# A change to a kernel

A Trainium2 kernel in raw Bass. Each change is traced through the code before it is run; then its result is given, and at the end why.

## The inputs

From the reference program:

~~~python
D_MODEL = 1024
BATCH = 1
SEQ = 256
DEPTH = 2
CHUNK = 64
N_A_LAYERS = DEPTH // 2
N_B_LAYERS = DEPTH - N_A_LAYERS
MIX_WIDTH = D_MODEL
MEM_TOKENS = 256
MEM_HEADS = 4
MEM_WIDTH = D_MODEL // 4
MEM_HEAD_DIM = MEM_WIDTH // MEM_HEADS
A_WIDTH = MIX_WIDTH - MEM_WIDTH
A_HEADS = 4
A_HEAD_DIM = A_WIDTH // A_HEADS
A_CONV = 4
B_HEAD_DIM = 64
B_HEADS = A_WIDTH // B_HEAD_DIM
B_WIDTH = B_HEADS * B_HEAD_DIM
BAND_CHUNKS = 9
BAND = BAND_CHUNKS * CHUNK
KV_PAD = BAND - CHUNK
MAX_REL = 128
REL_SIZE = MAX_REL + CHUNK
D_FF = ((8 * D_MODEL // 3 + 127) // 128) * 128
FFN_CONV = 3
A_IN = 4 * A_WIDTH + 2 * A_HEADS + MEM_WIDTH
B_IN = B_WIDTH + MEM_WIDTH
EPS = 1e-6
GRID_W = 64
CTX_LEN = 256
NA_HEADS = 8
NA_HEAD_DIM = 64
NA_WIDTH = NA_HEADS * NA_HEAD_DIM
NA_KH = 8
NA_KW = 16
HG_HEADS = 4
HG_KEY_DIM = 128
HG_VAL_DIM = 128
HG_KEY = HG_HEADS * HG_KEY_DIM
HG_VAL = HG_HEADS * HG_VAL_DIM
HG_CHUNK = 32
D_FF_2 = 2816
CONV_W = 3
N_EVEN = (DEPTH + 1) // 2
N_ODD = DEPTH // 2
def setup_inputs(seed=0):
    out = dict(first_inputs(seed))
    for name, value in second_inputs(seed + 1).items():
        if name != "x":
            out[name + "_2"] = value
    return out
def setup_inputs(seed=0):
    import zlib
    import numpy as np
    out = dict(_drawn_inputs(seed))
    spreads = {}
    factors = {'a_conv_b': 6.293,
     'ffn_conv_b': 3.687,
     'norm_mix_w_2': 4.556,
     'norm_ffn_w_2': 5.873,
     'na_rpb_2': 8.0,
     'hg_lb_logits_2': 8.0,
     'hg_norm_w_2': 8.0,
     'od_conv_b_2': 64.0,
     'ffn_conv_b_2': 8.0,
     'final_norm_w_2': 8.228}
    for name, (base, spread) in spreads.items():
        noise = np.random.default_rng([zlib.crc32(name.encode()), seed]).standard_normal(out[name].shape)
        drawn = base * np.exp(spread * noise) if base else spread * noise
        out[name] = __import__('jax').numpy.asarray(drawn.astype(out[name].dtype))
    for name, factor in factors.items():
        out[name] = (out[name] * factor).astype(out[name].dtype)
    return out
~~~

## The kernel

This version passes the check below. Parts that the changes do not touch are left out, as marked.

~~~python
import concourse.bass as bass
from concourse import mybir
from contextlib import ExitStack
FP = mybir.dt.float32
FR = mybir.dt.float32r
U32 = mybir.dt.uint32
ACT = mybir.ActivationFunctionType
ALU = mybir.AluOpType
AXX = mybir.AxisListType.X
P = 128
D = 1024
KB = D // P
T = 256
EPS = 1e-6
FF = 2816
NI = FF // 256
RING = 3
NEG = -1e30
MH, MD = 4, 192
BH = 12
HGH = 4
CH = 32
# ... lines 23 to 26 left out
def beside(order, prefix):
    out = []
    for n, name in enumerate(order):
        if name == "ada":
            out.append((f"{prefix}{order[:n].count(name)}", 1, "ada", None))
        elif name not in order[:n]:
            kind = "tm" if name[:-1] in ("kv_v", "a_v") else "fm"
            out.append((name, 1, kind, "lat2" if name.startswith("b_q") else "lat"))
    return out
STREAM = [
    ("mk0", 1, "fm", "ctx"), ("mv0", 1, "tm", "ctx"), ("mk1", 1, "fm", "ctx"), ("mv1", 1, "tm", "ctx"),
    ("a_qm", 1, "fm", "lat"), *beside(A_BESIDE, None), ("a_qk", 4, "fm", "lat"), ("a_o", 3, "fm", "lat"),
# ... lines 39 to 47 stand in the diff
class Job:
    def __init__(self, unit, kind, half, src, number, banked):
        self.unit, self.kind, self.half, self.src = unit, kind, half, src
        self.number, self.banked = number, banked
def plan():
    jobs, unit, number, banked, last, ada, seen, split = {}, 0, 0, 0, [], {}, 0, [0]
    for name, units, kind, src in STREAM:
# ... lines 55 to 66 left out
        jobs[name] = out
# ... lines 68 to 71 left out
        return ("g", "u")[u]
    return ("g", "u", "down")[(u - 2) % 3] if u < 3 * NI - 1 else "down"
# ... lines 74 to 79 stand in the diff
        if name == "ada":
            out[n] = ("ada", f"{prefix}{order[:n].count(name)}")
        else:
            out[n] = (order[:n].count(name), JOBS[name][0])
# ... lines 84 to 87 left out
for _n, _w in [("mix_g", 16), ("ffn_g", 16), ("kv_g", 8), ("fin_g", 8), ("mix_w2", 16), ("ffn_w2", 16),
               ("fin_w2", 8), ("a_conv", 60), ("a_head", 6), ("ffn_conv", 4 * NI * 8), ("od_conv", 32),
               ("ada_b", 96), ("hg_lb", 16), ("hg_w", 4), ("cc", 16), ("gate_b", 8)]:
    VECS[_n] = (_at, _w)
    _at += _w
# ... lines 93 to 99 stand in the diff
HCONS = {"m_f": (0, T), "m_b": (T, T), "scan_f": (512, 512), "scan_b": (1024, 512)}
def build(nc, io, out):
    JN = JOBS
    with ExitStack() as ctx:
        def sb(name, shape, dt=FP):
            return ctx.enter_context(nc.sbuf_tensor(name, shape, dt))
        def sem(name):
            return ctx.enter_context(nc.semaphore(name))
# ... lines 108 to 120 left out
        ones = sb("ones", [P, P])
        gw = sb("gw", [P, KB, 8])
        lb = sb("lb", [P, 4, 2, HGH])
        rs = sb("rs", [P, T])
        var = sb("var", [P, T])
# ... lines 126 to 130 left out
        def area(at, *shape):
            n = 1
            for s in shape:
                n *= s
            assert at + n <= arena_floats, (at, n)
            a = arena[:, at:at + n]
            if len(shape) == 1:
                return a
            if len(shape) == 2:
                return a.rearrange("p (a b) -> p a b", b=shape[1])
            return a.rearrange("p (a b c) -> p a b c", b=shape[1], c=shape[2])
# ... lines 142 to 147 left out
        s_am = [idle(1536, T), idle(1792, T)]
# ... lines 149 to 181 left out
        hf = [area(0, HGH, 512), area(2048, HGH, 512)]
        hv = area(4096, 4, 512)
        hq = area(6144, HGH, T)
        hg = area(7168, HGH, T)
# ... lines 186 to 188 left out
        s_q = [area(11264 + T * i, T) for i in range(2)]
        s_k = [area(11776 + T * i, T) for i in range(2)]
# ... lines 191 to 200 stand in the diff
        ogc = area(2048, 2, T)
        ocu = area(2560, 2, T)
        ocv = area(3072, 2, T)
        def vc(name, c=0, n=1):
            at = VECS[name][0] + c
            return vec[:, at:at + n]
        def cn(name):
            if name in HCONS:
                return idle(*HCONS[name])
            at, w = CONS[name]
            return con[:, at:at + w]
        def psum(name):
            return ctx.enter_context(nc.psum_tensor(name, [P, 512], FP))
        L = [psum("L0"), psum("L1")]
        Dn = [psum(f"D{i}") for i in range(4)]
        M0 = psum("M0")
        N0 = psum("N0")
        ident = cn("ident")
# ... lines 219 to 221 left out
        def tile(h, qb, q, k, w, v, mix, bufs, bias=None, nb=0, needs=None):
            pr = (h % 2) * 64
            return dict(w=w, pr=pr, qb=qb, mix=mix + h // 2, bias=bias, nb=nb, v=v, p=bufs[0], needs=needs,
                        t=bufs[1], q=q[pr:pr + 64, h // 2, qb * P:qb * P + P], k=k(slice(pr, pr + 64), h // 2, w))
        def memory_tiles(layer, q, bufs, needs):
            return [tile(h, qb, q, lambda p, c, w: mkv[p, layer, 0, c * T:c * T + w], T,
                         [mkv[:, layer, 1, kb * 256 + h * 64:kb * 256 + h * 64 + 64] for kb in range(2)],
                         6, bufs, needs=needs) for h in range(4) for qb in range(2)]
        T_A = memory_tiles(0, qm, (a_p, a_t), "a_qm")
        T_B = memory_tiles(1, bqm, (b_p, b_t), "b_qm") + \
            [tile(h, qb, bq, lambda p, c, w: bk[p, c, 0:w], P * (qb + 1),
# ... lines 233 to 239 stand in the diff
        NARROW = ([Dn[0], Dn[1]], [Dn[2]], [N0[:, 0:T], Dn[3][:, 0:T]])
        WIDE = ([Dn[0], Dn[1], L[1]], [Dn[2], Dn[3]], [N0[:, 0:T], L[0][:, 0:T]])
        ld = {n: sem(f"ld_{n}") for n in ("x", "mem", "vec", "con", "gate", "ctx", "band", "nbias", "hcons")}
        raw_full = [sem(f"raw_full{i}") for i in range(RING)]
        raw_used = [sem(f"raw_used{i}") for i in range(RING)]
        unit_hi = sem("unit_hi")
        job_done, job_evac = sem("job_done"), sem("job_evac")
        out_done = sem("out_done")
        dve_step, act_step = sem("dve_step"), sem("act_step")
        R = {n: sem(n) for n in (
            "ones_set", "cc_ready", "rows_clear", "ada_out", "ada_turned", "ctx_hi", "ctx_lo", "sq_done", "ss_done", "rv_done", "rs_done", "t_done",
            "h_hi_done", "h_lo_done", "x_ready", "mod_ready", "q_silu", "o_sig",
            "gate_tm", "gate_sum", "gate_T", "gate_in", "gate_e", "gate_l", "row_ready", "em_exp", "em_ready",
            "acol_T", "acol_ready", "ml_s", "ml_arg", "ml_e", "ml_mask", "ml_p", "ml_num", "ml_sq", "ml_ss",
            "ml_post", "ml_rv", "ml_rs", "ml_h", "mix_hi_done", "mix_lo_done", "ffn_act", "hdh_done", "hdl_done", "down_done",
# ... lines 255 to 262 left out
        def evacuated(name):
            j = JOBS[name][0]
            return j.banked
        def stored(name):
            return JOBS[name][-1].banked + 1
# ... lines 268 to 273 left out
        def _(sp):
# ... lines 275 to 282 left out
            for v in range(whole * RING, NU):
                sp.wait_ge(*used(v - RING))
                sp.dma_start(raw[v % RING][:], io["units"][v]).then_inc(raw_full[v % RING], 16)
# ... lines 286 to 290 left out
        def _(gp):
            def windows(ap, pattern):
                return bass.AP(tensor=ap.tensor, offset=ap.offset, ap=pattern)
            nc.gpsimd.memset(ones[:], 1.0).then_inc(R["ones_set"], 1)
            gp.wait_ge(ld["con"], 16)
            for h in range(MH):
                gp.wait_ge(R["ml_e"], h + 1)
                for c in (0, T):
                    nc.gpsimd.tensor_tensor(m_e[:, c:c + P], m_e[:, c:c + P], cn("causal"), ALU.mult) \
                        .then_inc(R["ml_mask"], 1)
            gp.wait_ge(R["rs_done"], 3)
            for h in range(BH):
                for qb in range(2):
                    w = P * (qb + 1)
                    gp.dma_start(band[:, h, P * qb:P * qb + w],
                                 windows(io["relx"][h, P * (1 - qb):256], [[1, P], [1, w]])) \
                        .then_inc(ld["band"], 16)
            gp.wait_ge(R["hdl_done"], 2 * NI)
            gp.dma_start(ctxx, io["ctx"]).then_inc(ld["ctx"], 16)
# ... lines 310 to 328 stand in the diff
                act.wait_ge(*used(j.unit))
                if copied[0]:
                    act.wait_ge(R["ada_turned"], copied[0])
                A.activation(ada_row[:], m_rows, ACT.Copy).then_inc(R["ada_out"], 1)
                copied[0] += 1
            def upto(v):
                while made[0] <= min(v, NU - 1):
                    if made[0] not in ADA_UNITS:
                        hi(made[0])
                    made[0] += 1
            def jobs(name, after=None):
                for n, j in enumerate(JOBS[name]):
                    upto(j.unit + 2)
                    if after:
                        act.wait_ge(job_evac, j.banked + 1)
                        after(n, j)
# ... lines 345 to 347 left out
            def root():
                stats[0] += 1
                act.wait_ge(R["rv_done"], stats[0])
                A.activation(rs[:], var[:], ACT.Sqrt).then_inc(R["rs_done"], 1)
# ... lines 352 to 356 left out
            def apply(shift=None, col=0, before=None):
                base = KB * applied[0]
                applied[0] += 1
                if before:
                    act.wait_ge(job_done, before)
                for k in range(KB):
                    act.wait_ge(R["t_done"], base + k + 1)
                    dst = h_hi[:, k, col:col + T]
# ... lines 365 to 370 left out
            def attention(tl, t0, g0, banks, beside={}, after={}):
                n = len(tl)
                SB_, PT_, OB = banks
                for i in range(n + 5):
                    if i < n:
# ... lines 376 to 379 left out
                        A.activation(a["p"][g % 3][:, 0:a["w"]], SB_[g % len(SB_)][:, 0:a["w"]], ACT.Exp,
                                     bias=small[g % 3][:, 0:1], accum_out=small[g % 3][:, 1:2]) \
# ... lines 382 to 394 left out
                    kind, j = beside.get(i, (None, None))
# ... lines 396 to 399 left out
                    kind, j = beside.get(i - 2, (None, None))
# ... lines 401 to 460 left out
            def q_silu(n, j):
                dst = (aq if n < 3 else ak)[:, 2 * (n % 3):2 * (n % 3) + 2, :]
                A.activation(dst, m_y[n % 2], ACT.Silu).then_inc(R["q_silu"], 1)
            def o_sig(n, j):
                dst = ao[:, 2 * n:2 * n + 2, :]
# ... lines 466 to 476 left out
            for h in range(MH + 1):
# ... lines 478 to 482 left out
                if h:
# ... lines 484 to 487 left out
                    A.activation(m_sq[:, 0, :], Dn[2][:, 0:T], ACT.Square).then_inc(R["ml_sq"], 1)
# ... lines 489 to 494 left out
            A.activation(m_v, m_v, ACT.Sqrt).then_inc(R["ml_rs"], 1)
# ... lines 496 to 516 left out
            stat(ctxx, lambda i: (ld["ctx"], 16))
            act.wait_ge(R["mod_ready"], 1)
# ... lines 519 to 538 stand in the diff
                s = e % 2
                if e < 2 * HGH:
                    act.wait_ge(R["hg_fg"], e + 1)
                    A.activation(s_b[s], s_fg[s], ACT.Ln).then_inc(R["hg_g"], 1)
                if 0 < e <= 2 * HGH:
# ... lines 544 to 546 left out
                    A.activation(s_kt.rearrange("p a b -> p (a b)"), Dn[1][:], ACT.Copy).then_inc(R["hg_kdt"], 1)
                    rows_out()
                if e < 2 * HGH:
# ... lines 550 to 552 left out
                    A.activation(s_q[s], s_b[s][:, 0:T], ACT.Exp).then_inc(R["hg_e"], 1)
                    A.activation(s_k[s], s_b[s][:, 0:T], ACT.Exp, scale=-1.0).then_inc(R["hg_e"], 1)
                    ends = s_b[s][:, CH - 1:T:CH] if s == 0 else s_b[s][:, 0:T:CH]
                    A.activation(s_dec[s][:], ends, ACT.Exp).then_inc(R["hg_e"], 1)
                    act.wait_ge(R["hg_bd"], e + 1)
                    A.activation(s_bd[s], s_bd[s], ACT.Exp).then_inc(R["hg_e"], 1)
                if 0 < e <= 2 * HGH:
# ... lines 560 to 569 stand in the diff
                    A.activation(rs[:], var[:], ACT.Sqrt).then_inc(R["hg_rs"], 1)
                    act.wait_ge(R["hg_h"], h + 1)
# ... lines 572 to 578 stand in the diff
            root()
            apply(lambda k: mod[:, 0, 24 + k, 0:1])
# ... lines 581 to 585 left out
            def o_round(n, j):
                if n % 2:
                    act.wait_ge(R["od_h"], n // 2 + 1)
                    A.activation(mix_hi[:, n - 1:n + 1, :], ocv, ACT.Copy).then_inc(R["mix_hi_done"], 1)
# ... lines 590 to 596 left out
        def _(dve):
            V = nc.vector
            steps, made, stats, applied, rounded = [0], [0], [0], [0], [0]
            def step(ins):
                ins.then_inc(dve_step, 1)
                steps[0] = steps[0] + 1
            def sync():
                dve.wait_ge(dve_step, steps[0])
            def lo(v):
                dve.wait_ge(unit_hi, SPLIT[v] + 1)
                V.tensor_tensor(wlo[v % RING][:], raw[v % RING][:], whi[v % RING][:].bitcast(FP), ALU.subtract) \
                    .then_inc(raw_used[v % RING], 1)
            def upto(v):
                while made[0] <= min(v, NU - 1):
                    if made[0] not in ADA_UNITS:
                        lo(made[0])
                    made[0] += 1
            def bank(j):
                return L[j.banked % 2]
            def jobs(name, evac, after={}):
                for n, j in enumerate(JOBS[name]):
                    upto(j.unit + 2)
                    dve.wait_ge(job_done, j.number + 1)
                    evac(n, j, bank(j)).then_inc(job_evac, 1)
                    if n in after:
                        after[n]()
            def pair(ap):
                return ap.rearrange("p (a b) -> p a b", b=T)
# ... lines 625 to 630 left out
            def apply(g, src=None, dst=None, shift=None, col=0, before=None, to_h=True):
                src = x if src is None else src
                dst = t if dst is None else dst
# ... lines 634 to 665 left out
            def attention(tl, t0, g0, mixbase, banks, beside={}, evac=None, after={}):
                n = len(tl)
                SB_, PT_, OB = banks
                for i in range(n + 4):
# ... lines 670 to 687 left out
                    kind, j = beside.get(i - 1, (None, None))
# ... lines 689 to 695 left out
            def residual(name, gate=None):
                def evac(n, j, b):
                    if gate is None:
                        dst = x[:, 2 * n:2 * n + 2, :]
# ... lines 700 to 704 left out
            def ffn(name, f, offsets, gate=None):
# ... lines 706 to 712 left out
                def tap(i, n):
                    def col(c):
# ... lines 715 to 759 left out
                for n in range(4):
# ... lines 761 to 767 left out
                    else:
                        for c in range(2):
                            dst = x[:, 2 * n + c, :]
# ... lines 771 to 849 left out
            def numerator(h):
                full, half, pr = pieces(h)
# ... lines 852 to 884 left out
            for h in range(MH):
                full, half, pr = pieces(h)
# ... lines 887 to 911 left out
            def mask_band():
                dve.wait_ge(ld["band"], 16 * 2 * BH)
                V.memset(band[64:128, :, 64:128], NEG).then_inc(R["bias_ready"], 1)
                V.memset(band[64:128, :, P + 192:P + 256], NEG).then_inc(R["bias_ready"], 1)
# ... lines 916 to 927 left out
            def modulation(layer, gains):
                dve.wait_ge(R["ada_turned"], 24 * (layer + 1))
                bias = vc("ada_b", 48 * layer, 48).unsqueeze(2).to_broadcast([P, 48, 2])
# ... lines 931 to 943 left out
            stat()
            apply(lambda k: gain[:, 0, k:k + 1], src=ctxx, shift=lambda k: mod[:, 0, k, 1:2], col=T)
# ... lines 946 to 957 stand in the diff
            step(V.tensor_tensor(lb[:, 0], lg[:, 0], lb[:, 2], ALU.subtract))
            V.tensor_tensor(lb[:, 1], lg[:, 1], lb[:, 2], ALU.subtract).then_inc(R["lb_in"], 1)
# ... lines 960 to 966 left out
            step(V.tensor_scalar(lb[:, 3], lb[:, 2], -1.0, 1.0, ALU.mult, ALU.add))
            step(V.memset(s_am[0], 0.0))
# ... lines 969 to 985 stand in the diff
                dve.wait_ge(R["hg_att"], e + 1)
# ... lines 987 to 1005 left out
            def states(e):
# ... lines 1007 to 1012 left out
                for a, b in zip(chunks[:-1], chunks[1:]):
# ... lines 1014 to 1017 left out
                    else:
                        step(ins)
# ... lines 1020 to 1030 stand in the diff
                if i < passes:
                    forget(i)
# ... lines 1033 to 1045 stand in the diff
                    dve.wait_ge(R["mix_hi_done"], MIX["B"] + h + 1)
                    V.tensor_tensor(mix_lo[:, 4 + h, :], hf[0][:, h, T:512], mix_hi[:, 4 + h, :].bitcast(FP),
                                    ALU.subtract).then_inc(R["mix_lo_done"], 1)
# ... lines 1049 to 1072 stand in the diff
            apply(lambda k: gain[:, 2, k:k + 1], shift=lambda k: mod[:, 0, 24 + k, 0:1])
            ffn("ffn2", 2, CENTRED3, lambda k: mod[:, 0, 40 + k, 0:1])
# ... lines 1075 to 1081 left out
            def short_conv(n):
                dve.wait_ge(job_evac, JOBS["o_cu"][2 * n + 1].banked + 1)
                at = VECS["od_conv"][0] + 8 * n
                if n:
                    dve.wait_ge(R["mix_lo_done"], MIX["na"] + n)
# ... lines 1087 to 1090 left out
                dve.wait_ge(R["mix_hi_done"], MIX["na"] + n + 1)
                V.tensor_tensor(mix_lo[:, 2 * n:2 * n + 2, :], ocv, mix_hi[:, 2 * n:2 * n + 2, :].bitcast(FP),
                                ALU.subtract).then_inc(R["mix_lo_done"], 1)
            for n, j in enumerate(JOBS["o_cu"]):
                upto(j.unit + 2)
                dve.wait_ge(job_done, j.number + 1)
                c_or_u(n, j, bank(j)).then_inc(job_evac, 1)
                dve.wait_ge(job_evac, j.banked + 1)
# ... lines 1099 to 1107 left out
        def _(pe):
            mm = nc.tensor.matmul
# ... lines 1110 to 1114 left out
            def job(j, first=False, h_base=None, mixed=None, parts=(0, 1)):
                s = j.unit % RING
                w = [r[s][:].rearrange("p (k n) -> p k n", n=256) for r in (whi, wlo)]
                rows = (mix_hi, mix_lo) if j.src == "mix" else (h_hi, h_lo)
                c0, cw = {"lat": (0, T), "lat2": (T, T), "mix": (0, T), "ctx": (T, T), "both": (0, 512)}[j.src]
                if 0 in parts:
                    pe.wait_ge(*used(j.unit))
                    if j.banked >= 2:
                        pe.wait_ge(job_evac, j.banked - 1)
                b = L[j.banked % 2]
                for part in (0,) if j.kind == "fm2" else parts:
                    for k in range(KB):
                        if first and part == 0 and h_base is not None:
                            pe.wait_ge(R["h_lo_done"], h_base + k + 1)
                        if first and part == 0 and mixed is not None:
                            pe.wait_ge(R["mix_lo_done"], mixed(k))
                        if j.kind in ("fm", "ffn"):
                            dst = b[:, part * T:part * T + T]
                            W = [q[:, k, part * P:part * P + P] for q in w]
                            H = [q[:, k, c0:c0 + cw] for q in rows]
                        elif j.kind == "fm2":
                            dst = b[:]
                            W = [q[:, k, j.half * P:j.half * P + P] for q in w]
                            H = [q[:, k, :] for q in rows]
                        else:
                            dst = b[:, part * 256:part * 256 + 256]
                            at = (c0 if j.kind == "tm" else j.half * T) + part * P
                            W = [q[:, k, at:at + P] for q in rows]
                            H = [q[:, k, :] for q in w]
                        ins = mm3(dst, W, H, k == 0, k == KB - 1)
                if 1 in parts:
                    ins.then_inc(job_done, 1)
            def jobs(name, fresh=False, after={}, mixed=None):
                for n, j in enumerate(JOBS[name]):
                    job(j, n == 0, h_in[0] if fresh else None, mixed)
                    if n == 0 and fresh:
                        h_in[0] += KB
                    if n in after:
                        after[n]()
            def turn(n):
                pe.wait_ge(R["ada_out"], n + 1)
# ... lines 1156 to 1163 stand in the diff
                for i in range(2):
                    for g in range(4):
                        k = 2 * g + i
                        ins = mm(m_rows[32 * g:32 * g + 2, :], sc[:, k, :], raw[v % RING][:, k * 256:k * 256 + 256],
                                 start=i == 0, stop=i == 1)
                ins.then_inc(raw_used[v % RING], 1)
# ... lines 1170 to 1179 left out
            def residual(name, mixed):
                if name == "e_out":
                    pe.wait_ge(R["mix_lo_done"], MIX["na"])
                jobs(name, after={1: lambda: sums(0), 2: lambda: sums(1)}, mixed=mixed)
                sums(2)
                sums(3)
# ... lines 1186 to 1191 stand in the diff
                        if g >= len(SB_):
# ... lines 1193 to 1208 stand in the diff
                        after[i]()
                    if 0 <= i - 2 < n:
# ... lines 1211 to 1218 left out
                    if i >= 3:
# ... lines 1220 to 1225 left out
                        dst = OB[(g0 + gg) % 2][pr:pr + 64, c:c + P]
# ... lines 1227 to 1230 left out
            def ffn(name, f):
                jl = JOBS[name]
                j0, u0, b0 = jl[0].number, jl[0].unit, jl[0].banked
                def chunk(r, i, which):
                    s = (u0 + r) % RING
                    pe.wait_ge(raw_used[s], i + ((u0 + r) // RING + 1))
                    pe.wait_ge(job_evac, i * 2 + (b0 + which - 1))
# ... lines 1238 to 1314 left out
            def scores(h):
                full, half, pr = pieces(h)
# ... lines 1317 to 1336 left out
            for h in range(MH):
                full, half, pr = pieces(h)
# ... lines 1339 to 1345 left out
                weighted(Dn[2][hp, T:512], lambda s: av[:, s, half * P + pr:half * P + pr + 64])
                weighted(Dn[3][:, 0:T], lambda s: ones[:, 0:P]).then_inc(R["ml_num"], 1)
# ... lines 1348 to 1355 stand in the diff
            jobs("kv_k0", fresh=True)
            jobs("b_qm", fresh=True)
# ... lines 1358 to 1360 left out
            ffn("ffn1", 1)
            stat()
# ... lines 1363 to 1377 stand in the diff
                for tb in range(2):
                    mm(Dn[0][:, tb * P:tb * P + P], s_k[d][:, tb * P:tb * P + P], s_q[d][:, tb * P:tb * P + P],
                       start=True, stop=True)
# ... lines 1381 to 1419 stand in the diff
            jobs("o_b", fresh=True)
            jobs("o_cu")
            residual("o_out", lambda k: MIX["na"] + k // 2 + 1)
            ffn("ffn3", 3)
def kernel(**inputs):
# ... lines 1425 to 1433 left out
    def units(w):
        n = w.shape[1] // 256
        return w.reshape(KB, P, n, 256).transpose(2, 1, 0, 3).reshape(n, P, 2048)
# ... lines 1437 to 1444 left out
    ev = [units(e[:, 512 * i:512 * i + 512]) for i in range(8)]
    oc, ou = units(o[:, D:2 * D]), units(o[:, 2 * D:])
    mem_kv = [units(a["mem_w_kv"][l]) for l in range(2)]
    ada = [units(a["ada_w_2"][l]) for l in range(2)]
# ... lines 1449 to 1454 left out
    stream = [
        mem_kv[0], mem_kv[1],
        units(wa[:, 3080:]), units(wa[:, 1536:2304]), units(wa[:, :1536]), units(wa[:, 2304:3072]), ada[0][:8],
        units(a["a_w_out"][0]),
# ... lines 1459 to 1465 stand in the diff
    ]
    def taps(w, b, order):
        return np.concatenate([cols(w[list(order)]).transpose(0, 2, 1), cols(b)[:, :, None]], axis=2)
# ... lines 1469 to 1486 left out
    same = (q // CH) == (k // CH)
# ... lines 1488 to 1495 left out
    cc = np.arange(64)[None, :]
    consts = {
        "ident": np.eye(P, dtype=f32), "flip": np.eye(P, dtype=f32)[::-1], "causal": (q <= k).astype(f32),
# ... lines 1499 to 1510 stand in the diff
        "units": np.concatenate(stream), "hcons": hcons, "relx": relx, "nax": nax,
    }
    nc = bacc.Bacc("TRN2", target_bir_lowering=False, num_devices=1)
    io = {}
    for n in arrays:
        arrays[n] = np.ascontiguousarray(arrays[n])
        io[n] = nc.dram_tensor(f"in_{n}", arrays[n].shape, FP, kind="ExternalInput").ap()
# ... lines 1518 to 1522 left out
~~~

## The check

Each version is built for the chip and then run in the instruction-level simulator with its race detector on. The run must end, and the outputs must be finite and agree with the reference within bounds. A version can fail by a data race, a semaphore race, a deadlock, NaN or inf, wrong values, a read of memory that it has not written, or a refusal by the build. The simulator fills memory that was never written with NaN and refuses most reads of bytes that still belong to an earlier tile.

## Change 1, to the kernel above

~~~diff
--- before.py
+++ after.py
@@ -39,9 +39,14 @@
     ("ada_a", 8, "ada", None), ("a_out", 4, "fm", "mix"), ("ffn0", 3 * NI, "ffn", "lat"),
     ("kv_k0", 1, "fm", "lat"), ("b_qm", 1, "fm", "lat2"), *beside(B_BESIDE, "ada_b"),
     ("b_out", 4, "fm", "mix"), ("ffn1", 3 * NI, "ffn", "lat"),
-    ("e_ff", 2, "fm2", "both"), ("e_fb", 2, "fm2", "both"), ("e_hi", 2, "tm2", "both"),
-    ("e_hq", 2, "fm", "lat"), ("e_hg", 2, "fm", "lat"), ("ada_h", 24, "ada", None),
-    ("e_nq", 2, "fm", "lat"), ("e_nk", 2, "fm2", "both"), ("e_nv", 2, "tm2", "both"),
+    ("e_ff0", 1, "fm2", "both"), ("e_fb0", 1, "fm2", "both"), ("e_hi0", 1, "tm2", "both"), ("e_hq0", 1, "fm", "lat"),
+    ("e_ff1", 1, "fm2", "both"), ("ada_h0", 3, "ada", None),
+    ("e_hg0", 1, "fm", "lat"), ("e_hq1", 1, "fm", "lat"), ("ada_h1", 3, "ada", None),
+    ("e_fb1", 1, "fm2", "both"), ("ada_h2", 3, "ada", None),
+    ("e_hi1", 1, "tm2", "both"), ("ada_h3", 3, "ada", None),
+    ("e_hg1", 1, "fm", "lat"), ("e_nk0", 1, "fm2", "both"), ("ada_h4", 6, "ada", None),
+    ("e_nk1", 1, "fm2", "both"), ("ada_h5", 6, "ada", None),
+    ("e_nq", 2, "fm", "lat"), ("e_nv", 2, "tm2", "both"),
     ("e_out", 4, "fm", "mix"), ("ffn2", 3 * NI, "ffn", "lat"),
     ("o_b", 4, "fm", "lat"), ("o_cu", 8, "fm", "lat"), ("o_out", 4, "fm", "mix"), ("ffn3", 3 * NI, "ffn", "lat"),
 ]
@@ -74,6 +79,12 @@
 JOBS, NU, LAST, ADA, SPLIT = plan()
 MODS = [(n, j) for n in ADA for j in JOBS[n]]
 ADA_UNITS = {j.unit for _, j in MODS}
+def prior_job(v):
+    same = [u for u in range(v % RING, v, RING) if u not in ADA_UNITS]
+    return LAST[same[-1]] if same else 0
+H_BESIDE = [JOBS["e_ff1"], JOBS["e_hg0"] + JOBS["e_hq1"], JOBS["e_fb1"], JOBS["e_hi1"],
+            [JOBS["e_hg1"][0], JOBS["e_nk0"][0]], [JOBS["e_nk0"][1]], [JOBS["e_nk1"][0]], [JOBS["e_nk1"][1]]]
+H_ADA = ADA["ada_h0"]
 def pieces_beside(order, prefix):
     out = {}
     for n, name in enumerate(order):
@@ -93,7 +104,7 @@
 NVEC = _at
 CONS = {}
 _at = 0
-for _n, _w in [("ident", 128), ("flip", 128), ("causal", 128), ("row4", 4), ("fold", 2), ("na", 64)]:
+for _n, _w in [("ident", 128), ("flip", 128), ("causal", 128), ("row4", 4), ("fold", 2)]:
     CONS[_n] = (_at, _w)
     _at += _w
 NCON = _at
@@ -191,10 +202,10 @@
         s_kt = area(12288, 4, P)
         s_st = area(12800, NCH, P)
         s_vb = area(13824, 2, 512)
-        nbias = area(0, 48, 64)
-        nq = area(3072, 4, T)
-        nk = area(4096, 4, 512)
-        nv = area(6144, 4, 512)
+        nk = [hf[0][:, 0, :], hf[1][:, 0, :], hf[0][:, 1, :], hf[1][:, 1, :]]
+        nv = hv
+        nq = hq
+        nbias = area(10752, 48, 64)
         n_p = [area(8192 + 512 * i, 512) for i in range(3)]
         n_t = [area(9728 + 512 * i, 512) for i in range(2)]
         ogb = area(0, KB, T)
@@ -233,7 +244,7 @@
                   [bv[:, kb, h * 64:h * 64 + 64] for kb in range(qb + 1)], 0, (b_p, b_t),
                   band[:, h, P * qb:P * qb + P * (qb + 1)], P * (qb + 1), f"b_q{h // 4}")
              for h in range(BH) for qb in range(2)]
-        T_N = [tile(h, qb, nq, lambda p, c, w: nk[p, c, 0:w], 512,
+        T_N = [tile(h, qb, nq, lambda p, c, w: nk[c][p, 0:w], 512,
                     [nv[:, kb, h * 64:h * 64 + 64] for kb in range(4)], 0, (n_p, n_t),
                     nbias[:, h * 6 + 2 - 2 * qb:h * 6 + 6 - 2 * qb, :].rearrange("p a b -> p (a b)"), T)
                for h in range(8) for qb in range(2)]
@@ -310,19 +321,15 @@
             gp.wait_ge(R["h_lo_done"], KB * 7)
             gp.dma_start(t[:].rearrange("p k n -> p (k n)")[:, 0:1536], io["hcons"]).then_inc(ld["hcons"], 16)
             gp.wait_ge(R["mix_lo_done"], MIX["hg"])
-            for half in range(2):
-                for h in range(8):
-                    gp.dma_start(nbias[64 - 64 * half:128 - 64 * half, 6 * h:6 * h + 6, :],
-                                 windows(io["nax"][h, 1 - half, 0:64], [[1, 64], [127, 6], [1, 64]])) \
-                        .then_inc(ld["nbias"], 16)
+            gp.dma_start(nbias, io["nax"]).then_inc(ld["nbias"], 16)
         @block.scalar
         def _(act):
             A = nc.scalar
             made, stats, applied, copied = [0], [0], [0], [0]
             def hi(v):
                 act.wait_ge(raw_full[v % RING], 16 * (v // RING + 1))
-                if v >= RING:
-                    act.wait_ge(job_done, LAST[v - RING])
+                if prior_job(v):
+                    act.wait_ge(job_done, prior_job(v))
                 A.activation(whi[v % RING][:], raw[v % RING][:], ACT.Copy).then_inc(unit_hi, 1)
             def rows_out():
                 name, j = MODS[copied[0]]
@@ -519,20 +526,16 @@
             apply(lambda k: mod[:, 0, k, 1:2], T)
             stat(x, lambda i: (R["t_done"], KB * 5 + 2 * i + 2))
             apply(lambda k: mod[:, 0, k, 0:1])
-            def f_sig(d):
-                def run(n, j):
-                    A.activation(hf[d][:, n, :], hf[d][:, n, :], ACT.Sigmoid).then_inc(R["hgf_sig"], 1)
-                return run
-            def hq_silu(dst):
-                def run(n, j):
-                    A.activation(dst[:, 2 * n:2 * n + 2, :], dst[:, 2 * n:2 * n + 2, :], ACT.Silu) \
-                        .then_inc(R["hgq_silu"], 1)
-                return run
-            jobs("e_ff", f_sig(0))
-            jobs("e_fb", f_sig(1))
-            jobs("e_hi")
-            jobs("e_hq", hq_silu(hq))
-            jobs("e_hg", hq_silu(hg))
+            def f_sig(d, h):
+                A.activation(hf[d][:, h, :], hf[d][:, h, :], ACT.Sigmoid).then_inc(R["hgf_sig"], 1)
+            def silu(a):
+                A.activation(a, a, ACT.Silu).then_inc(R["hgq_silu"], 1)
+            def of(name, half=0):
+                act.wait_ge(job_evac, JOBS[name][half].banked + 1)
+            jobs("e_ff0", lambda n, j: f_sig(0, n if j.half == 0 else 1))
+            jobs("e_fb0", lambda n, j: f_sig(1, n if j.half == 0 else 1))
+            jobs("e_hi0")
+            jobs("e_hq0", lambda n, j: silu(hq[:, 0:2, :]))
             act.wait_ge(R["lb_in"], 1)
             A.activation(lb[:, 0:2], lb[:, 0:2], ACT.Exp).then_inc(R["lb_exp"], 1)
             for e in range(2 * HGH + 2):
@@ -560,10 +563,29 @@
                     rows_out()
                 if e == 2 * HGH:
                     upto(JOBS["e_nq"][0].unit + 1)
+                if e < 2 * HGH:
+                    upto(H_BESIDE[e][-1].unit)
+                if e == 2:
+                    for h in (2, 3):
+                        of("e_ff1", h - 2)
+                        f_sig(0, h)
+                if e == 3:
+                    of("e_hg0")
+                    silu(hg[:, 0:2, :])
+                    of("e_hq1")
+                    silu(hq[:, 2:4, :])
+                if e == 4:
+                    for h in (2, 3):
+                        of("e_fb1", h - 2)
+                        f_sig(1, h)
+                if e == 6:
+                    of("e_hg1")
+                    silu(hg[:, 2:4, :])
                 if e >= 2 and e % 2 == 0:
                     h = e // 2 - 1
                     act.wait_ge(R["hg_o"], e)
-                    A.activation(hf[0][:, h, 0:T], L[h % 2][:, 0:T], ACT.Square).then_inc(R["hg_sq"], 1)
+                    A.activation(hf[1][:, h, 0:T], N0[:, 0:T], ACT.Copy).then_inc(R["hg_sq"], 1)
+                    A.activation(hf[0][:, h, 0:T], N0[:, 0:T], ACT.Square).then_inc(R["hg_sq"], 1)
                 if e >= 3 and e % 2 == 1:
                     h = (e - 3) // 2
                     act.wait_ge(R["hg_rv"], h + 1)
@@ -572,7 +594,6 @@
                     A.activation(mix_hi[:, 4 + h, :], hf[0][:, h, T:512], ACT.Copy).then_inc(R["mix_hi_done"], 1)
             rows_out()
             jobs("e_nq")
-            jobs("e_nk")
             jobs("e_nv")
             attention(T_N, len(T_A) + len(T_B), 10, WIDE)
             jobs("e_out", lambda n, j: square(x, n))
@@ -946,12 +967,10 @@
             stat()
             dve.wait_ge(R["h_lo_done"], rounded[0])
             apply(lambda k: gain[:, 1, k:k + 1], shift=lambda k: mod[:, 0, k, 0:1])
-            for d, name in ((0, "e_ff"), (1, "e_fb")):
+            for d, name in ((0, "e_ff0"), (1, "e_fb0")):
                 jobs(name, lambda n, j, b, d=d: V.tensor_copy(hf[d][:, n, :], b[:]))
-            jobs("e_hi", lambda n, j, b: V.tensor_copy(hv[:, 2 * (n % 2):2 * (n % 2) + 2, 256 * (n // 2):256 * (n // 2) + 256],
-                                                       pair(b[:])))
-            jobs("e_hq", lambda n, j, b: V.tensor_copy(hq[:, 2 * n:2 * n + 2, :], pair(b[:])))
-            jobs("e_hg", lambda n, j, b: V.tensor_copy(hg[:, 2 * n:2 * n + 2, :], pair(b[:])))
+            jobs("e_hi0", lambda n, j, b: V.tensor_copy(hv[:, 2 * n:2 * n + 2, 0:256], pair(b[:])))
+            jobs("e_hq0", lambda n, j, b: V.tensor_copy(hq[:, 0:2, :], pair(b[:])))
             lg = vc("hg_lb", 0, 16).rearrange("p (l d h) -> p l d h", l=2, d=2)
             step(V.tensor_tensor(lb[:, 2], lg[:, 0], lg[:, 1], ALU.max))
             sync()
@@ -969,17 +988,18 @@
             step(V.memset(s_am[1], 0.0))
             sync()
             dve.wait_ge(ld["hcons"], 16)
-            dve.wait_ge(R["hgf_sig"], 2 * HGH)
-            dve.wait_ge(R["hgq_silu"], 4)
             chunk_mask = [cn("m_f"), cn("m_b")]
             resets = [cn("scan_f"), cn("scan_b")]
             def values(h):
+                if h == 2:
+                    dve.wait_ge(job_evac, JOBS["e_hi1"][0].banked + 1)
                 for tb in range(2):
                     for c in range(4):
                         V.tensor_scalar(s_vb[:, tb, c * P:c * P + P], hv[:, tb, h * P:h * P + P],
                                         cn("row4")[:, c:c + 1], None, ALU.mult).then_inc(R["hg_vb"], 1)
             def forget(e):
                 h, d = e // 2, e % 2
+                dve.wait_ge(R["hgf_sig"], 4 * (h // 2) + 2 * d + h % 2 + 1)
                 V.tensor_scalar(s_fg[d], hf[d][:, h, :], lb[:, 3, d, h:h + 1], lb[:, 2, d, h:h + 1],
                                 ALU.mult, ALU.add).then_inc(R["hg_fg"], 1)
             def mask(e):
@@ -1020,11 +1040,23 @@
                         sync()
             def decayed(e):
                 h, d = e // 2, e % 2
+                dve.wait_ge(R["hgq_silu"], 1 if h < 2 else 3)
                 dve.wait_ge(R["hg_e"], 4 * e + 4)
                 sync()
                 step(V.tensor_tensor(s_q[d], s_q[d], hq[:, h, :], ALU.mult))
                 step(V.tensor_tensor(s_k[d], s_k[d], s_fg[d][:, 0:T], ALU.mult))
                 V.tensor_tensor(s_bd[d], s_bd[d], s_fg[d], ALU.mult).then_inc(R["hg_kd"], 1)
+            homes = {}
+            for n in range(2):
+                homes[JOBS["e_ff1"][n]], homes[JOBS["e_fb1"][n]] = hf[0][:, 2 + n, :], hf[1][:, 2 + n, :]
+                homes[JOBS["e_hi1"][n]] = hv[:, 2 * n:2 * n + 2, 256:512]
+                homes[JOBS["e_nk0"][n]], homes[JOBS["e_nk1"][n]] = nk[n], nk[2 + n]
+                homes[JOBS[f"e_hg{n}"][0]] = hg[:, 2 * n:2 * n + 2, :]
+            homes[JOBS["e_hq1"][0]] = hq[:, 2:4, :]
+            def store(j):
+                dve.wait_ge(job_done, j.number + 1)
+                b = bank(j)[:]
+                V.tensor_copy(homes[j], b if j.kind == "fm2" else pair(b)).then_inc(job_evac, 1)
             values(0)
             passes = 2 * HGH
             for i in range(passes + 3):
@@ -1033,13 +1065,16 @@
                 if i >= 4 and i % 2 == 0:
                     h = i // 2 - 2
                     dve.wait_ge(R["hg_rs"], h + 1)
-                    step(V.scalar_tensor_tensor(hf[1][:, h, 0:T], L[h % 2][:, 0:T], vc("hg_w", h), rs[:],
+                    dve.wait_ge(R["hgq_silu"], 2 if h < 2 else 4)
+                    step(V.scalar_tensor_tensor(hf[1][:, h, 0:T], hf[1][:, h, 0:T], vc("hg_w", h), rs[:],
                                                 ALU.mult, ALU.mult))
                     sync()
                     V.tensor_tensor(hf[0][:, h, T:512], hf[1][:, h, 0:T], hg[:, h, :], ALU.mult) \
                         .then_inc(R["hg_h"], 1)
                 if i < passes:
                     decays(i)
+                if 1 < i <= passes + 1 and len(H_BESIDE[i - 2]) == 2:
+                    store(H_BESIDE[i - 2][1])
                 if 0 < i <= passes:
                     mask(i - 1)
                 if i >= 4 and i % 2 == 0:
@@ -1049,24 +1084,24 @@
                 if i >= 3 and i % 2:
                     h = (i - 3) // 2
                     dve.wait_ge(R["hg_ss"], h + 1)
-                    step(V.tensor_scalar(var[:], N0[:, 0:T], 1.0 / P, EPS, ALU.mult, ALU.add))
+                    step(V.tensor_scalar(var[:], N0[:, T:512], 1.0 / P, EPS, ALU.mult, ALU.add))
                     sync()
                     V.reciprocal(var[:], var[:]).then_inc(R["hg_rv"], 1)
                 if 0 < i <= passes:
+                    store(H_BESIDE[i - 1][0])
                     states(i - 1)
                 if i < passes:
                     decayed(i)
+                    upto(H_BESIDE[i][-1].unit)
+                if i == passes:
+                    upto(JOBS["e_nq"][1].unit)
                 if i and i % 2 == 0 and i < passes:
                     values(i // 2)
             upto(JOBS["e_nq"][0].unit + 1)
             modulation(1, [(3, 8, 0, "mix_w2", KB), (4, 32, 0, "ffn_w2", KB)])
             jobs("e_nq", lambda n, j, b: V.tensor_scalar(nq[:, 2 * n:2 * n + 2, :], pair(b[:]), 0.125, None, ALU.mult))
-            jobs("e_nk", lambda n, j, b: V.tensor_copy(nk[:, n, :], b[:]))
             jobs("e_nv", lambda n, j, b: V.tensor_copy(nv[:, 2 * (n % 2):2 * (n % 2) + 2, 256 * (n // 2):256 * (n // 2) + 256],
                                                        pair(b[:])))
-            dve.wait_ge(ld["nbias"], 16 * 16)
-            V.tensor_tensor(nbias, nbias, cn("na").unsqueeze(1).to_broadcast([P, 48, 64]), ALU.add) \
-                .then_inc(R["bias_ready"], 1)
             attention(T_N, len(T_A) + len(T_B), 10, MIX["hg"], WIDE)
             residual("e_out", lambda k: mod[:, 0, 16 + k, 0:1])
             stat()
@@ -1156,8 +1191,8 @@
                 for c in range(2):
                     ins = mm(m_cols[:, 2 * n + c, :], ada_row[:, c * P:c * P + P], cn("fold"), start=True, stop=True)
                 ins.then_inc(R["ada_turned"], 1)
-            def modulate(name, u, first=False):
-                v, n = JOBS[name][u].unit, ADA[name] + u
+            def modulate(n, first=False):
+                v = MODS[n][1].unit
                 if not first:
                     turn(n - 1)
                 pe.wait_ge(raw_full[v % RING], 16 * (v // RING + 1))
@@ -1186,6 +1221,7 @@
             def attention(tl, t0, g0, mixbase, banks, beside={}, after={}):
                 n = len(tl)
                 SB_, PT_, OB = banks
+                wide = banks is WIDE
                 for i in range(n + 3):
                     if i < n:
                         a, g = tl[i], t0 + i
@@ -1193,16 +1229,16 @@
                             pe.wait_ge(R["at_exp"], g - len(SB_) + 1)
                         if a["needs"]:
                             pe.wait_ge(job_evac, stored(a["needs"]))
-                        if a["bias"] is not None:
+                        if a["bias"] is not None and not wide:
                             pe.wait_ge(R["bias_ready"], 2)
                         b = SB_[g % len(SB_)]
                         ins = mm(b[:, 0:a["w"]], a["q"], a["k"], start=True, stop=a["bias"] is None)
                         if a["bias"] is not None:
-                            ins = mm(b[:, 0:a["nb"]], cn("flip"), a["bias"], start=False, stop=True)
+                            ins = mm(b[:, 0:a["nb"]], ident if wide else cn("flip"), a["bias"], start=False, stop=True)
                         ins.then_inc(R["at_sc"], 1)
                     kind, j = beside.get(i, (None, None))
                     if kind == "ada":
-                        modulate(j, 0, j.endswith("_b0"))
+                        modulate(ADA[j], j.endswith("_b0"))
                     elif kind is not None:
                         job(j, parts=(kind,))
                     if i in after:
@@ -1348,8 +1384,8 @@
                 pe.wait_ge(R["ml_sq"], 2 * h + 2)
                 mm(N0[:, 0:T], ones[:, 0:P], m_sq[:, 0, :], start=True, stop=False)
                 mm(N0[:, 0:T], ones[hp, 0:P], m_sq[hp, 1, :], start=False, stop=True).then_inc(R["ml_ss"], 1)
-                modulate("ada_a", 2 * h, h == 0)
-                modulate("ada_a", 2 * h + 1)
+                modulate(2 * h, h == 0)
+                modulate(2 * h + 1)
             turn(7)
             residual("a_out", lambda k: MIX["memA"] + (k // 3 + 1 if k < 6 else 0))
             ffn("ffn0", 0)
@@ -1363,15 +1399,14 @@
             stat()
             h_in[0] += KB
             pe.wait_ge(R["mod_ready"], 1)
-            jobs("e_ff", fresh=True)
-            jobs("e_fb")
-            jobs("e_hi")
-            jobs("e_hq")
-            jobs("e_hg")
-            pe.wait_ge(job_evac, evacuated("e_nq"))
+            jobs("e_ff0", fresh=True)
+            jobs("e_fb0")
+            jobs("e_hi0")
+            jobs("e_hq0")
+            pe.wait_ge(job_evac, stored("e_hi0"))
             def head_sums(h):
-                pe.wait_ge(R["hg_sq"], h + 1)
-                mm(N0[:, 0:T], ones[:, 0:P], hf[0][:, h, 0:T], start=True, stop=True).then_inc(R["hg_ss"], 1)
+                pe.wait_ge(R["hg_sq"], 2 * h + 2)
+                mm(N0[:, T:512], ones[:, 0:P], hf[0][:, h, 0:T], start=True, stop=True).then_inc(R["hg_ss"], 1)
             for e in range(2 * HGH):
                 h, d = e // 2, e % 2
                 pe.wait_ge(R["hg_kd"], e + 1)
@@ -1381,39 +1416,44 @@
                 for b in range(4):
                     ins = nc.tensor.transpose(Dn[1][:, b * P:b * P + P], s_bd[d][:, b * P:b * P + P], ident)
                 ins.then_inc(R["hg_att"], 1)
-                modulate("ada_h", 3 * e, e == 0)
+                modulate(H_ADA + 3 * e, e == 0)
+                job(H_BESIDE[e][0])
                 if d == 0 and h:
                     head_sums(h - 1)
                 pe.wait_ge(R["hg_kdt"], e + 1)
                 if d == 0:
                     pe.wait_ge(R["hg_vb"], 8 * h + 8)
+                if e == 4:
+                    pe.wait_ge(job_evac, stored("e_hi1"))
                 for tb in range(2):
                     mm(Dn[1][:, 0:P], s_kt[:, 2 + tb, :], hv[:, 2 + tb, h * P:h * P + P], start=tb == 0,
                        stop=tb == 1)
                 for tb in range(2):
                     ins = mm(Dn[2 + tb][:], s_kt[:, tb, :], s_vb[:, tb, :], start=True, stop=True)
                 ins.then_inc(R["hg_u"], 1)
-                modulate("ada_h", 3 * e + 1)
+                modulate(H_ADA + 3 * e + 1)
+                if len(H_BESIDE[e]) == 2:
+                    job(H_BESIDE[e][1])
                 pe.wait_ge(R["hg_am"], e + 1)
                 pe.wait_ge(R["hg_st"], e + 1)
-                if d == 0 and h >= 2:
-                    pe.wait_ge(R["hg_h"], h - 1)
+                if d == 0 and h:
+                    pe.wait_ge(R["hg_sq"], 2 * h)
                 for tb in range(2):
-                    mm(L[h % 2][:, tb * P:tb * P + P], hv[:, tb, h * P:h * P + P], s_am[d][:, tb * P:tb * P + P],
+                    mm(N0[:, tb * P:tb * P + P], hv[:, tb, h * P:h * P + P], s_am[d][:, tb * P:tb * P + P],
                        start=d == 0 and tb == 0, stop=False, skip_group_check=True)
                 for c in range(NCH):
-                    ins = mm(L[h % 2][:, c * CH:c * CH + CH], s_st[:, c, :], s_q[d][:, c * CH:c * CH + CH],
+                    ins = mm(N0[:, c * CH:c * CH + CH], s_st[:, c, :], s_q[d][:, c * CH:c * CH + CH],
                              start=False, stop=d == 1 and c == NCH - 1, skip_group_check=True)
                 ins.then_inc(R["hg_o"], 1)
-                modulate("ada_h", 3 * e + 2)
+                modulate(H_ADA + 3 * e + 2)
+            job(JOBS["e_nq"][0])
             head_sums(HGH - 1)
             turn(47)
+            job(JOBS["e_nq"][1])
+            jobs("e_nv")
             pe.wait_ge(R["mix_lo_done"], MIX["hg"])
-            jobs("e_nq")
-            jobs("e_nk")
-            jobs("e_nv")
             pe.wait_ge(job_evac, evacuated("e_out"))
-            pe.wait_ge(R["bias_ready"], 3)
+            pe.wait_ge(ld["nbias"], 16)
             attention(T_N, len(T_A) + len(T_B), 10, MIX["hg"], WIDE)
             residual("e_out", lambda k: MIX["hg"] + min(k + 1, 4))
             ffn("ffn2", 2)
@@ -1459,7 +1499,9 @@
         ffn_units(up[0][:, FF:], up[0][:, :FF], a["ffn_w_down"][0]),
         np.stack([kv[0], bw[3]] + [by_name[n] for n in dict.fromkeys(side)]), units(a["b_w_out"][0]),
         ffn_units(up[1][:, FF:], up[1][:, :FF], a["ffn_w_down"][1]),
-        ev[4], ev[5], ev[6], ev[3], ev[7], ada[1], ev[0], ev[1], ev[2], units(a["ev_w_out_2"][0]),
+        ev[4][:1], ev[5][:1], ev[6][:1], ev[3][:1], ev[4][1:], ada[1][:3], ev[7][:1], ev[3][1:], ada[1][3:6],
+        ev[5][1:], ada[1][6:9], ev[6][1:], ada[1][9:12], ev[7][1:], ev[1][:1], ada[1][12:18], ev[1][1:], ada[1][18:],
+        ev[0], ev[2], units(a["ev_w_out_2"][0]),
         ffn_units(up2[0][:, :FF], up2[0][:, FF:], a["ffn_w_down_2"][0]),
         units(o[:, :D]), np.stack([oc, ou], 1).reshape(8, P, 2048), units(a["od_w_out_2"][0]),
         ffn_units(up2[1][:, :FF], up2[1][:, FF:], a["ffn_w_down_2"][1]),
@@ -1499,12 +1541,14 @@
         "m_f": np.tile((same & (q <= k)).astype(f32), (1, 2)), "m_b": np.tile((same & (q >= k)).astype(f32), (1, 2)),
         "scan_f": scan_f, "scan_b": scan_b, "row4": (i[:, None] // CH == np.arange(4)[None]).astype(f32),
         "fold": (i[:, None] % 32 == np.arange(2)[None]).astype(f32),
-        "na": np.where((cc >= start) & (cc < start + 16), 0, NEG).astype(f32)[::-1],
     }
     cons = np.concatenate([consts[n] for n in CONS], axis=1)
     hcons = np.concatenate([consts[n] for n in HCONS], axis=1)
     relx = np.pad(a["b_rel_bias"][0][:, ::-1], ((0, 0), (127, 193)), mode="edge")
-    nax = np.pad(a["na_rpb_2"][0][:, 4:11, :], ((0, 0), (0, 0), (48, 48)))
+    rpb = np.pad(a["na_rpb_2"][0][:, 4:11, :], ((0, 0), (0, 0), (48, 48)))
+    row, col = (1 - i // 64)[:, None, None] + np.arange(6)[None, :, None], (63 - c[:, None, None]) + cc[None]
+    inside = ((cc >= start) & (cc < start + 16))[:, None, None, :]
+    nax = np.where(inside, rpb[:, row, col].transpose(1, 0, 2, 3), f32(NEG)).reshape(P, 48, 64)
     arrays = {
         "x": rows(a["x"][0]), "mem": rows(a["mem"][0]), "ctx": rows(a["ctx_2"][0]),
         "vecs": vecs, "cons": cons, "gate": wa[:, 3072:3080].reshape(KB, P, 8).transpose(1, 0, 2),
~~~

### Trace

1. Inventory, in diff order.
- STREAM: the `e_*` units are split and interleaved with `ada_h0..h5`.
- `prior_job`, `H_BESIDE`, `H_ADA` are new.
- CONS loses `na`.
- `nk` aliases rows of `hf`, `nv` is `hv`, `nq` is `hq`, and `nbias` moves to 10752. `T_N` follows.
- GpSimd: one nbias DMA.
- ACT: `hi` waits on `prior_job`. Sigmoid and silu move partly into the loop. N0 is copied and squared.
- DVE: first units only before the loop, `store(j)` inside it, finer `hgf_sig`/`hgq_silu` waits, var from N0[:, T:512].
- PE: `modulate(n)`, jobs inside the loop, o in N0[:, 0:T], sums in N0[:, T:512], `ident` for the wide bias.
- Host: stream order, and `nax` prebuilt.

2. Host order against STREAM. Relative units: ff0 0, fb0 1, hi0 2, hq0 3, ff1 4, ada 5-7, hg0 8, hq1 9, ada 10-12, fb1 13, ada 14-16, hi1 17, ada 18-20, hg1 21, nk0 22, ada 23-28, nk1 29, ada 30-35, nq 36-37, nv 38-39. The host list `ev[4][:1], ev[5][:1], ev[6][:1], ev[3][:1], ev[4][1:], ada[1][:3], ev[7][:1] ...` is the same sequence. `MODS[H_ADA + 3e + k]` walks the 24 ada units in order.

3. Can `hi(v)` overwrite whi under a reader? An ada unit never touches whi, so the last non-ada unit in the slot is the reader. Unit 13 (slot 1) waits on unit 4, unit 29 on 17, unit 37 on 22. (The offset of these numbers mod 3 is not visible. Another offset keeps the differences and so the same pairs.) wlo follows through `unit_hi`.

4. Can the raw ring stall? Unit v needs v-3 used.
- e=1: hi(9) needs unit 6 used, modulate 1 in PE e=0.
- e=2: 13 needs 10, the modulate at the start of e=1.
- e=3: 17 needs 14, the start of e=2, and 16 needs lo(13), DVE end of i=2.
- e=4: 22 needs 19, the middle of e=3.
- e=6: 29 needs 26, the start of e=5.
- e=8: 37 needs 34, the middle of e=7, whose row turn is served by `rows_out` printed before this `upto`.
Each supplier is earlier in the pipeline. DVE calls `upto` after `decayed(i)`, whose `hg_e` increments ACT makes before its own `upto`.

5. PSUM L banks. Is each evacuated two jobs back? `H[e][0]` needs `H[e-1][0]`, stored at i=e before `decayed(e)`. `H[e][1]` needs `H[e-1][1]`, stored at i=e+1 after `decays(e+1)` and before `mask(e)`. `decays(e+1)` needs the Ln at the head of ACT e+1, not the end of PE e. For the single entries, e=6 needs `H[4][1]` (i=6), e=7 needs `H[5][0]` (i=6), nq[0] needs `H[6][0]` (i=7), nq[1] needs `H[7][0]` (i=8). DVE stores run in bank order: H[i-2][1], then H[i-1][0].

6. Do the ACT waits close a cycle? e=2 wants ff1[1], stored at i=2. e=3 wants hg0 (i=2) and hq1 (i=3, after decays(3)). e=4 wants fb1[1] (i=4). e=6 wants hg1 (i=5). At e=3 the odd block waits `hg_h` 1, from DVE i=4. That needs forget(4) with `hgf_sig` 5, given at ACT e=2, and `hgq_silu` 2, given earlier in e=3. No cycle appears.

7. Counts. `hgf_sig`: ff0 1-2, fb0 3-4, ff1 5-6, fb1 7-8. The formula gives e=0:1, 1:3, 2:2, 3:4, 4:5, 5:7, 6:6, 7:8, all matching. `hgq_silu`: hq0 1, hg0 2, hq1 3, hg1 4. `decayed` wants 1 or 3, the gate multiply 2 or 4.

8. hv. `values(2)` at i=4 waits for e_hi1[0], stored earlier in i=4. PE at e=4 waits `stored("e_hi1")`, which DVE gives at i=5 after decays(5). decays(5) needs forget(5), with `hgf_sig` 7 from ACT e=4, and Ln(5). Neither needs `hg_u` of e=4.

9. N0 accumulation: can `head_sums` start=True clear the bits of an open o group? PSUM bits clear over the whole bank and written quadrants, as the Trainium skill's PSUM page states. `head_sums(h-1)` runs at d=0 before o(h) opens and after `hg_sq` 2h, when o(h-1) is closed and read. None falls between d=0 and d=1. The o group's one start=True clears the bank, and tb=1 overwrites.

10. N0 bank conflict? That page also makes PE write against another engine's access to one bank and quadrant an error, even at disjoint columns.
- ACT reads o at e=2h+2. PE's next N0 write waits `hg_sq` 2h+2, which counts both Copy and Square.
- DVE reads N0[:, T:512] at i=3 after `hg_ss`, then `sync()`, then `states(2)`. PE's o at e=2 waits `hg_st` 3, after that read.
- i=5 and i=7 repeat this. At i=9 PE writes only L and the turn's columns until `mix_lo_done` MIX["hg"].
- The placement of m_cols and m_rows is left out. B's attention already reads N0 on other engines beside modulates, which points to another bank.

11. hf overwritten by nk. nk[0] = hf[0] row 0 is stored at i=6. Head 0's square is read by PE (DVE saw `hg_ss` at i=3), and mix_hi and mix_lo are finished at i=4. nk[1] is stored at i=6, its last DVE read at i=4. nk[2] is stored at i=7, head 1 finishing at i=6. nk[3] is stored at i=8, its last read at i=6. ACT's copy into hf[1][:, h, 0:T] follows forget(2h+1), already waited as `hg_fg`.

12. nq over hq: evacuation follows the loop, so `decayed` is past. nv over hv: its jobs follow PE's hv reads, and matmuls complete in order. nbias spans 10752..13824, ending where s_vb begins and starting where n_t ends. It covers scan scratch, but its DMA waits `mix_lo_done` MIX["hg"], after every head. PE waits `ld["nbias"]` 16, a single DMA's full count.

13. nax values. Before, partition 127-q held rpb[h, 1-half+j, 63-c+col], turned by `flip`. Now row i holds `(1 - i // 64) + j` and `63 - c + cc`, used with `ident`. Row maximum is 6 of 7, column maximum 126 of 127. The result is (128, 8, 6, 64), reshaped to 48. The shape of `c` is in a left-out line; `c[:, None, None]` fits a 1-D c. The mask is no longer reversed, as `ident` requires.

14. Tail. PE runs nq[0] (hi/lo at e=8, i=8), head_sums(3), and turn(47), fed by ACT's last `rows_out` after `hg_h` 4. That needs DVE i=10, which needs ACT's Sqrt at e=9 and, through it, the sums. Then nq[1], then nv, which needs nq evacuated after `modulation(1)` sees 48 turns. All are ordered without a cycle.

15. Weighing. No fault was found. The riskiest new access is DVE's read of N0[:, T:512] while o shares the bank. It is closed by `pe.wait_ge(R["hg_st"], e + 1)`, raised only after the synced read. What remains is in left-out lines: the psum aliases and the shape of `c`. The forecast is that the version passes.

Verdict before the run: it passes the check (chance of passing: 86 in 100).

### Result

The version passed the check. It also gave the right result on a Trainium2 chip.

## Why change 1 passed

A near version deadlocked:

~~~text
DeadlockException: Deadlock detected!
simulate(): machine quiescent with 9 timeline(s) still parked — deadlock:
  Core 0: DVE waits for PE, PE waits for DVE.
  The program has branches, so an instruction said to be still to come may never run.
  Core 0: DVE is stuck at I-3269 (TensorScalarPtr, kernel.py:1087): hg_ss (Sem194) is 3 and must be >= 4. PE I-9207 (Matmult, kernel.py:1407) would add 1, but comes 49 instructions after I-9157, where PE is stuck.
[cut]
~~~

From that version to this one:

~~~diff
--- before.py
+++ after.py
@@ -1094,4 +1094,6 @@
                     decayed(i)
                     upto(H_BESIDE[i][-1].unit)
+                if i == passes:
+                    upto(JOBS["e_nq"][1].unit)
                 if i and i % 2 == 0 and i < passes:
                     values(i // 2)
~~~

The easiest place to break is the end of the loop. PE issues `job(JOBS["e_nq"][0])` before `head_sums(HGH - 1)`, and that job waits `pe.wait_ge(*used(j.unit))`. DVE's last in-loop split before that point goes only to `e_nk1`'s unit. Its next one, `upto(JOBS["e_nq"][0].unit + 1)`, comes after the loop. `if i == passes:` with `upto(JOBS["e_nq"][1].unit)` splits both `e_nq` units at i=8, before DVE needs the last sums at i=9.

The near version lacks exactly those two lines. Its message has DVE stuck with `hg_ss` at 3, needing 4. That is the i=9 wait, h=3, `dve.wait_ge(R["hg_ss"], h + 1)`. The missing increment is a PE Matmult 49 instructions after the one where PE is parked, which fits PE standing at the start of the `e_nq` job ahead of `head_sums(3)`. The part of the message shown does not print PE's semaphore; it is likely the `e_nq` unit's wlo count. DVE would raise it only after the loop, so each waits for the other.

The deciding rule comes from the code and the message: a queue runs in order, so a producer's split must precede its own wait on anything that the consumer issues later.

The trace in hindsight. The forecast was right. Step 14 holds the deciding order, "nq[0] (hi/lo at e=8, i=8), head_sums(3)", and step 4 shows that those splits can run: unit 37 needs unit 34 used, the middle modulate of e=7. The trace did not single this out. Step 15 ranked the shared N0 bank first and never quoted the `i == passes` line. Step 3 could not see the unit offset, but its pairs do not depend on it. Step 10 rested on the unprinted place of `m_cols` and `m_rows`, and step 13 on the unprinted shape of `c`. The pass in the check and the right result on the chip settle the values of `nax`. They leave no sign of a collision in N0 in those runs.

To carry over. When a matmul job is moved ahead of a sum that another engine waits for, check that this engine prepares the job's weights before that wait, on the last trips and just past the loop too.
